# Two adaptively modulated mixer layers followed by two attention blocks

A Trainium2 kernel in Tile, and a series of changes to it. Each change is traced through the code, then its result is given.

Each of two layers runs a convolution branch, a gated linear attention and a latent attention, merges them, and ends with a normalised feed-forward part. The tensor engine multiplies weights split into two F32R parts, with PSUM results in four `mm` and four `at` slots, while the scalar and vector engines evacuate them. The modulation tiles `mod[0]` and `mod[1]` hold six rows each; `ada_start` fills two rows of `mod[0]`, and the generator behind `self.adas` computes the rest in small steps that `ada_next` places between layer 0's other work. Tile derives the waits between accesses to a tile from the order in which the code reads and writes that tile, so a read of a row of `mod` is ordered only against writes that the code has already issued.

## The inputs

The reference program's inputs, by name, type and shape:

~~~text
x: float32 [1, 256, 1024]
c: float32 [1, 1024]
ctx: float32 [1, 256, 1024]
c_ctx: float32 [1024]
w_ada: float32 [2, 1024, 6144]
b_ada: float32 [2, 6144]
w_in: float32 [2, 1024, 8928]
b_in: float32 [2, 8928]
gla_wa_f: float32 [2, 16, 512]
gla_ba_f: float32 [2, 512]
gla_wa_b: float32 [2, 16, 512]
gla_ba_b: float32 [2, 512]
gla_norm_g: float32 [2, 1024]
gla_wo: float32 [2, 1024, 1024]
mla_q_norm: float32 [2, 384]
mla_kv_norm: float32 [2, 256]
mla_wuq: float32 [2, 384, 1536]
mla_wukv: float32 [2, 256, 2048]
mla_wo: float32 [2, 1024, 1024]
conv_dw: float32 [2, 31, 1024]
conv_db: float32 [2, 1024]
conv_ln_g: float32 [2, 1024]
conv_ln_b: float32 [2, 1024]
conv_wo: float32 [2, 1024, 1024]
w_out: float32 [2, 1024, 1024]
ln1_g: float32 [2, 1024]
ln1_b: float32 [2, 1024]
ffn_wup: float32 [2, 1024, 5632]
ffn_dw: float32 [2, 3, 5632]
ffn_db: float32 [2, 5632]
ffn_wdown: float32 [2, 2816, 1024]
ln2_g: float32 [2, 1024]
ln2_b: float32 [2, 1024]
p_2: float32 [2, 1, 256, 256]
positions_2: int32 [1, 256]
w_in_sb_2: float32 [1, 1024, 3072]
w_out_sb_2: float32 [1, 1024, 1024]
w_in_dil_2: float32 [1, 1024, 4608]
w_out_dil_2: float32 [1, 512, 1024]
w_in_dsa_2: float32 [0, 1024, 3656]
w_out_dsa_2: float32 [0, 1024, 1024]
w_in_moba_2: float32 [0, 1024, 3072]
w_out_moba_2: float32 [0, 1024, 1024]
g_mix_pre_2: float32 [2, 1024]
g_mix_post_2: float32 [2, 1024]
g_ffn_pre_2: float32 [2, 1024]
g_ffn_post_2: float32 [2, 1024]
w_ff_in_2: float32 [2, 1024, 4096]
w_ff_out_2: float32 [2, 4096, 1024]
g_ple_2: float32 [2, 1024]
w_ple_gate_2: float32 [2, 1024, 1024]
w_ple_2: float32 [2, 256, 1024]
~~~

## The kernel

This version passes the check below. Parts that the changes do not touch are left out, as marked.

~~~python
from contextlib import ExitStack
from fractions import Fraction
import numpy as np
import concourse.bass as bass
from concourse import mybir
F32 = mybir.dt.float32
F32R = mybir.dt.float32r
BF16 = mybir.dt.bfloat16
I32 = mybir.dt.int32
U8 = mybir.dt.uint8
ALU = mybir.AluOpType
AF = mybir.ActivationFunctionType
AX = mybir.AxisListType
PSUM = bass.MemoryType.PSUM
P = 128
D = 1024
NK = 8
TX = 256
T2 = 512
ALPHA = 4.0 ** 0.25
EPS = 1e-6
MLA_SCALE = 192.0 ** -0.5
FFC = 22
NEG = -1.0e30
CQ, CK, CV, CR = 0, 512, 1024, 2048
CAF, CAB, CMQ, CMKV, CMKR, CCONV, CGATE = 3072, 3088, 3104, 3488, 3744, 3808, 5856
def _fm(v):
    return np.asarray(v).reshape(-1, P).T
def _ws(w, width):
    k, m = w.shape
    return w.reshape(k // P, P, m // width, width).transpose(2, 1, 0, 3).reshape(m // width, P, -1)
def _as(w, kper, width):
    k, n = w.shape
    a = w.reshape(k // (P * kper), kper, P, n // width, width)
    return a.transpose(3, 0, 2, 1, 4).reshape(-1, P, kper * width)
def _pairs(a, b):
    k = a.shape[0]
    return np.stack([a.reshape(k, -1, P), b.reshape(k, -1, P)], axis=2).reshape(k, -1)
# ... lines 39 to 70 left out
_SMALL = {"b_in": (8928,), "conv_dw": (31, 1024), "conv_db": (1024,), "conv_ln_g": (1024,), "conv_ln_b": (1024,),
          "gla_norm_g": (1024,), "mla_q_norm": (384,), "mla_kv_norm": (256,), "ln1_g": (1024,), "ln1_b": (1024,),
          "ln2_g": (1024,), "ln2_b": (1024,), "ffn_dw": (3, 5632), "ffn_db": (5632,)}
_, OFF = _small({k: np.zeros(v, np.float32) for k, v in _SMALL.items()})
# ... lines 75 to 118 left out
    for j in range(4):
        sel[32 * j, 2 * j] = sel[32 * j + 1, 2 * j + 1] = 1.0
    c["k_sel"] = sel
    return c
def pack(a):
    o = {}
    f = np.ascontiguousarray
    def put(name, arr):
        o[name] = f(arr)
    put("xT", np.concatenate([a["x"][0].T, a["ctx"][0].T], axis=1).reshape(NK, P, T2))
    put("cT", np.stack([_fm(a["c"][0]), _fm(a["c_ctx"])], axis=2).reshape(P, 16))
    put("ada", np.stack([a["w_ada"][l].reshape(NK, P, 6, D).transpose(2, 0, 1, 3) for l in range(2)]))
    put("ada0", a["w_ada"][0][:, :2048].reshape(NK, P, 2, 2, 512).transpose(3, 0, 1, 2, 4).reshape(2, NK, P, D))
    put("bada", np.concatenate([_fm(a["b_ada"][l]) for l in range(2)], axis=1))
    put("small", np.stack([_small({k: a[k][l] for k in _SMALL})[0] for l in range(2)]))
    for l in range(2):
        w = a["w_in"][l]
        put(f"wconv{l}", _ws(_pairs(w[:, CCONV:CCONV + 1024], w[:, CCONV + 1024:CCONV + 2048]), P))
        put(f"wqk{l}", _ws(_pairs(w[:, CQ:CQ + 512], w[:, CK:CK + 512]), P))
        put(f"wv{l}", _as(w[:, CV:CV + 1024], 4, 256))
        put(f"wr{l}", _ws(w[:, CR:CR + 1024], P))
        put(f"waf{l}", _ws(w[:, CAF:CAF + 32], 32))
        kr = w[:, CMKR:CMKR + 64]
        put(f"wmla{l}", _ws(np.concatenate([w[:, CMQ:CMQ + 384], w[:, CMKV:CMKV + 256], kr, kr], axis=1), P))
        put(f"wgate{l}", _ws(w[:, CGATE:CGATE + 3072], P))
        put(f"wo_gla{l}", _ws(a["gla_wo"][l], P))
        put(f"wo_mla{l}", _ws(a["mla_wo"][l], P))
        put(f"wo_conv{l}", _ws(a["conv_wo"][l], P))
        put(f"wout{l}", _ws(a["w_out"][l], P))
        uq = a["mla_wuq"][l].reshape(384, 8, 192)
        put(f"wuqn{l}", _ws(uq[:, :, :128].reshape(384, 1024), P))
        put(f"wuqr{l}", _ws(uq[:, :, 128:].reshape(384, 512), 128))
        ukv = a["mla_wukv"][l].reshape(256, 4, 2, 2, 128).transpose(0, 1, 3, 2, 4)
        put(f"wukv{l}", _ws(ukv.reshape(256, 2048), 512))
        put(f"wup{l}", _ws(_pairs(a["ffn_wup"][l][:, :2816], a["ffn_wup"][l][:, 2816:]), P))
        put(f"wdn{l}", _ws(a["ffn_wdown"][l], P))
        z = np.zeros((33, 2, 512), np.float32)
        z[0:16, 0], z[32, 0] = a["gla_wa_f"][l], a["gla_ba_f"][l]
        z[16:32, 1], z[32, 1] = a["gla_wa_b"][l], a["gla_ba_b"][l]
        put(f"wga{l}", z.reshape(33, 2, 4, P).transpose(2, 0, 1, 3))
        put(f"bv{l}", np.broadcast_to(a["b_in"][l][CV:CV + 1024], (P, 1024)))
    wi = a["w_in_sb_2"][0]
    put("sbqk", _ws(_pairs(wi[:, :1024], wi[:, 1024:2048]), P))
    put("sbv", _as(wi[:, 2048:], 2, 512))
    put("sbo", _ws(a["w_out_sb_2"][0], P))
    wd = a["w_in_dil_2"][0].reshape(1024, 3, 3, 512)
    put("dqk", np.concatenate([_ws(_pairs(wd[:, g, 0], wd[:, g, 1]), P) for g in range(3)]))
    put("dv", np.concatenate([_as(wd[:, g, 2], 2, 512) for g in range(3)]))
    put("dlo", _ws(a["w_out_dil_2"][0], 256))
    for i in range(2):
        put(f"ffi{i}", _ws(a["w_ff_in_2"][i], P))
        put(f"ffo{i}", _ws(a["w_ff_out_2"][i], P))
        put(f"plg{i}", _ws(a["w_ple_gate_2"][i], P))
        put(f"ple{i}", _ws(a["w_ple_2"][i], 512))
    put("pT", np.stack([a["p_2"][i, 0].T.reshape(2, P, TX).transpose(1, 0, 2).reshape(P, 512) for i in range(2)]))
    put("g2", np.concatenate([_fm(a[n + "_2"][i]) for i in range(2) for n in G2], axis=1))
    put("pos", a["positions_2"].astype(np.int32).reshape(2, P).T)
    for k, v in _consts().items():
        put(k, v)
    return o
class Builder:
    HP = 100000
    CAT = ((1, 2), (2, 6))
    AAT = (0, 2, 4, 6)
    AM = 1
    AF = (8, 0)
    W2 = (4, 4)
    LP = 400
    CPM = 5
    GRP = 3
    GRO = 2
    CONVS = ((0, 1, 1, 1), (1, 1, 1, 1))
    PLB = 3
    ATB = 3
    def __init__(self, tc, I, out, dump=None, upto=None):
        self.tc, self.nc, self.I, self.out = tc, tc.nc, I, out
        self.dumps = dump or {}
        self.upto = upto
        self.n = 0
    def t(self, pool, shape, dt=F32, tag=None, bufs=None):
        self.n += 1
        kw = {}
        if bufs is not None:
            kw["bufs"] = bufs
        return pool.tile(shape, dt, name=f"{tag}_{self.n}", tag=tag, **kw)
    def chunks(self, pool, n, dt, tag, k=NK, bufs=None):
        return [self.t(pool, [P, n], dt, tag, bufs or k) for _ in range(k)]
    marks = None
    def mark(self, name):
        if self.marks is not None:
            self.marks.append((int(self.nc.get_next_instruction_name()[2:]), name))
    def dump(self, name, aps):
        if name in self.dumps:
            for c, ap in enumerate(aps):
                self.nc.gpsimd.dma_start(out=self.dumps[name][:, c, :], in_=ap)
    def tmp(self, n=512, tag="tmp", bufs=2):
        return self.t(self.tp, [P, self.tw], F32, tag, bufs)[:, :n]
    def mmps(self):
        return self.t(self.pmm, [P, 512], F32, "mm")
    def atps(self):
        return self.t(self.pat, [P, 512], F32, "at") if self.pat else self.mmps()
    def bigps(self):
        return self.t(self.pbig, [P, 1024], F32, "big")
    def col(self, n=4):
        return self.t(self.tp, [P, 8], F32, "col", 8)[:, :n]
    def split(self, hi, lo, src):
        self.nc.scalar.copy(out=hi, in_=src)
        self.nc.vector.tensor_tensor(out=lo, in0=src, in1=hi.bitcast(F32), op=ALU.subtract)
    def load(self, ap, width):
        nc = self.nc
        with self.tc.high_priority(self.HP):
            wf = self.t(self.wp, [P, 1024], F32, "wf", self.wb[0])
            nc.sync.dma_start(out=wf[:, :width], in_=ap)
            wh = self.t(self.wp, [P, 1024], F32R, "wh", self.wb[1])
            wl = self.t(self.wp, [P, 1024], F32R, "wl", self.wb[1])
            nc.scalar.copy(out=wh[:, :width], in_=wf[:, :width])
            nc.vector.tensor_tensor(out=wl[:, :width], in0=wf[:, :width], in1=wh[:, :width].bitcast(F32), op=ALU.subtract)
        return wh, wl
    def mm3(self, ps, a, b, first, last):
        mm = self.nc.tensor.matmul
        mm(ps, a[0], b[0], start=first, stop=False)
        mm(ps, a[0], b[1], start=False, stop=False)
        mm(ps, a[1], b[0], start=False, stop=last)
    def ws(self, ap, k, x, c0, c1, width=P, ps=None, k0=0, first=True, last=True):
        w = self.load(ap, k * width)
        m = min(width, P)
        outs = []
        for i in range(max(1, width // P)):
            p = ps if ps is not None else self.mmps()
            for kk in range(k):
                o = kk * width + i * P
                self.mm3(p[:m, : c1 - c0], (w[0][:, o:o + m], w[1][:, o:o + m]),
                         (x[0][k0 + kk][:, c0:c1], x[1][k0 + kk][:, c0:c1]), first and kk == 0, last and kk == k - 1)
            outs.append(p)
        return outs
    def wsg(self, aps, x, c0, c1, k=NK):
        ws = [self.load(ap, k * P) for ap in aps]
        ps = [self.mmps() for _ in aps]
        for kk in range(k):
            for p, w in zip(ps, ws):
                self.mm3(p[:, : c1 - c0], (w[0][:, kk * P:kk * P + P], w[1][:, kk * P:kk * P + P]),
                         (x[0][kk][:, c0:c1], x[1][kk][:, c0:c1]), kk == 0, kk == k - 1)
        return ps
    def wsl(self, aps, x, c0, c1, group):
        group = min(group, self.GRP)
        if group:
            yield from self.wsg(aps[:group], x, c0, c1)
        for ap in aps[group:]:
            yield self.ws(ap, NK, x, c0, c1)[0]
    def as_(self, name, base, nb, x, toks, n=512, kper=2):
        pss = [self.mmps() for _ in toks]
        for b in range(nb):
            w = self.load(self.I[name][base + b], kper * n)
            for ps, tk in zip(pss, toks):
                for kk in range(kper):
                    k = b * kper + kk
                    sl = slice(tk * P, tk * P + P)
                    self.mm3(ps[:, :n], (x[0][k][:, sl], x[1][k][:, sl]),
                             (w[0][:, kk * n:kk * n + n], w[1][:, kk * n:kk * n + n]), k == 0, k == nb * kper - 1)
        return pss
    @staticmethod
    def sub(ap, off, dims):
        return bass.AP(tensor=ap.tensor, offset=ap.offset + off, ap=[ap.ap[0]] + [list(d) for d in dims])
    def pin(self):
        return self.tc.keep_in_program_order(self.nc.scalar.preload_act_table_set("natural_log_exp_and_others"))
    def tokens(self, S, n, ones, ps, o):
        for j in range(n // P):
            self.nc.tensor.matmul(ps[:, o + j:o + j + 1], S[:, j * P:(j + 1) * P], ones, start=True, stop=True)
    def spread(self, cols, n):
        ps = self.atps()
        for j in range(n // P):
            self.nc.tensor.matmul(ps[:, j * P:(j + 1) * P], self.sub(cols, j, [[0, P]]), self.ident, start=True, stop=True)
        return ps
    def rsq(self, v, m):
        r = self.col(m)
        self.nc.gpsimd.tensor_tensor(out=r, in0=v, in1=self.mhalf[:, :m], op=ALU.pow)
        return r
    def rms_cols(self, S, n, ones):
        m = n // P
        ps = self.atps()
        self.tokens(S, n, ones, ps, 0)
        v = self.col(m)
        self.nc.vector.tensor_scalar(out=v, in0=ps[:, :m], scalar1=EPS, scalar2=None, op0=ALU.add)
        return self.rsq(v, m)
    def rms_bc(self, S, n, ones):
        return self.spread(self.rms_cols(S, n, ones), n)
    def sumsq(self, S, c, src, n, sq=None):
        nc = self.nc
        if c == 0:
            nc.scalar.activation(out=S, in_=src, func=AF.Square)
        else:
            sq = self.tmp(n, "sq") if sq is None else sq
            nc.scalar.activation(out=sq, in_=src, func=AF.Square)
            nc.vector.tensor_tensor(out=S, in0=S, in1=sq, op=ALU.add)
    def ln_start(self, pool, n):
        return [self.t(pool, [P, 512], F32, x, 1)[:, :n] for x in ("lnK", "lnS", "lnQ")]
    def ln_chunk(self, st, z, c, n, prev, sq=None):
        nc = self.nc
        K, S, Q = st
        if c == 0:
            ps = self.atps()
            nc.tensor.matmul(ps[:, :n], self.ones128, z, start=True, stop=True)
            nc.scalar.copy(out=K, in_=ps[:, :n])
        nc.vector.tensor_tensor(out=z, in0=z, in1=K, op=ALU.subtract)
        if c == 1:
            nc.vector.tensor_tensor(out=S, in0=prev, in1=z, op=ALU.add)
        elif c > 1:
            nc.vector.tensor_tensor(out=S, in0=S, in1=z, op=ALU.add)
        self.sumsq(Q, c, z, n, sq)
    def ln_end(self, st, n):
        nc = self.nc
        _, S, Q = st
        m = n // P
        ps = self.atps()
        self.tokens(S, n, self.one_1024, ps, 0)
        self.tokens(Q, n, self.one_1024, ps, m)
        mean = self.atps()
        nc.tensor.matmul(mean[:, :n], self.ones1024, S, start=True, stop=True)
        a, b, v = self.col(m), self.col(m), self.col(m)
        nc.vector.tensor_copy(out=a, in_=ps[:, :m])
        nc.vector.scalar_tensor_tensor(out=b, in0=a, scalar=-1.0, in1=a, op0=ALU.mult, op1=ALU.mult)
        nc.vector.scalar_tensor_tensor(out=v, in0=ps[:, m:2 * m], scalar=EPS, in1=b, op0=ALU.add, op1=ALU.add)
        return mean, self.spread(self.rsq(v, m), n)
    def ln_apply(self, z, mean, r, n):
        nc = self.nc
        nc.vector.tensor_tensor(out=z, in0=z, in1=mean[:, :n], op=ALU.subtract)
        nc.vector.tensor_tensor(out=z, in0=z, in1=r[:, :n], op=ALU.mult)
    def ada_next(self):
        next(self.adas, None)
    def ada_start(self, half, pool):
        ps = self.mmps()
        for k in range(NK):
            wa = self.t(pool, [P, 1024], F32, "wa", 16)
            with self.tc.high_priority(self.HP):
                self.nc.sync.dma_start(out=wa, in_=self.I["ada0"][half, k])
            self.ada_mm(ps[:, :256], k, [wa[:, j * 256:j * 256 + 256] for j in range(4)])
        self.ada_end(ps, 2, 0, 0, half * 4)
    def ada_steps(self, l, which):
        ps = self.mmps()
        for k in range(NK):
            w = []
            for v in range(2):
                with self.tc.high_priority(self.HP):
                    wf = self.t(self.wp, [P, 1024], F32, "wf", self.wb[0])
                    self.nc.sync.dma_start(out=wf, in_=self.I["ada"][l, which + v, k])
                w += [wf[:, 0:512], wf[:, 512:1024]]
            self.ada_mm(ps, k, w)
            if k < NK - 1:
                yield
        self.ada_end(ps, 4, l, which, 0)
        yield
    def ada_mm(self, ps, k, w):
        for j in range(4):
            self.nc.tensor.matmul(ps[j * 32:j * 32 + 32], self.cf[:, k, :], w[j], start=k == 0, stop=k == NK - 1, skip_group_check=True)
    def ada_end(self, ps, nm, l, which, c0):
        nc = self.nc
        ms = self.tmp(nm * P, "sq")
        nc.scalar.copy(out=ms, in_=ps[:, :nm * P])
        pt = self.atps()
        for m in range(nm):
            nc.tensor.matmul(self.sub(pt, 2 * m, [[2 * nm, 4], [1, 2]]), ms[:, m * P:(m + 1) * P], self.sel, start=True, stop=True)
        for v in range(2):
            dst = self.mod[l][:, which + v, c0:c0 + 2 * nm, :]
            src = pt[:, v * 4 * nm:(v + 1) * 4 * nm].rearrange("p (c s) -> p c s", s=2)
            bias = self.sub(self.bada, l * 48 + (which + v) * 8 + c0, [[1, 2 * nm], [0, 2]])
            nc.vector.scalar_tensor_tensor(out=dst, in0=src, scalar=1.0 if which + v in (1, 4) else 0.0, in1=bias, op0=ALU.add, op1=ALU.add)
    def modcol(self, l, which, c, s):
        return self.mod[l][:, which, c, s:s + 1]
    def sm(self, l, name, c=0):
        o = OFF[name] + c
        return self.small[l][:, o:o + 1]
    def fold(self, l, which, lg, g, b):
        nc = self.nc
        f = self.t(self.cp, [P, 2, NK, 2], F32, "fold", 2)
        sc, sh = self.mod[l][:, which + 1], self.mod[l][:, which]
        gg = self.sub(self.small[lg], OFF[g], [[1, NK], [0, 2]])
        bb = self.sub(self.small[lg], OFF[b], [[1, NK], [0, 2]])
        nc.vector.tensor_tensor(out=f[:, 0], in0=sc, in1=gg, op=ALU.mult)
        nc.vector.tensor_tensor(out=f[:, 1], in0=sc, in1=bb, op=ALU.mult)
        nc.vector.tensor_tensor(out=f[:, 1], in0=f[:, 1], in1=sh, op=ALU.add)
        return f
    def affine(self, hi, lo, src, scale, bias, streams):
        nc = self.nc
        n = TX * streams
        v = self.tmp(n)
        for s in range(streams):
            sl = slice(s * TX, s * TX + TX)
            nc.scalar.activation(out=v[:, sl], in_=src[:, sl], func=AF.Identity, scale=scale(s), bias=bias(s))
        self.split(hi[:, :n], lo[:, :n], v)
# ... lines 408 to 434 left out
    def conv_post(self, l, cv, st, streams):
        nc = self.nc
        n = TX * streams
        mean, r = self.ln_end(st, n)
        for c in range(NK):
            self.ln_apply(cv[c], mean, r, n)
        for c in range(NK):
            nc.scalar.activation(out=cv[c], in_=cv[c], func=AF.Silu, scale=self.sm(l, "cg", c), bias=self.sm(l, "cb", c))
# ... lines 443 to 462 left out
    def gla_r(self, l, h, r, c, n):
        ps = self.ws(self.I[f"wr{l}"][c], NK, h, 0, n)[0]
        self.nc.scalar.activation(out=r[c], in_=ps[:, :n], func=AF.Silu, bias=self.sm(l, "b_r", c), scale=1.0)
    def gla_af(self, l, h, zt):
        nc = self.nc
        ps = self.ws(self.I[f"waf{l}"][0], NK, h, 0, T2, width=32)[0]
        nc.gpsimd.memset(zt[32:33, :], 1.0)
        nc.scalar.activation(out=zt[0:32, :], in_=ps[:32, :], func=AF.Identity, bias=self.small[l][0:32, OFF["b_af"]:OFF["b_af"] + 1], scale=1.0)
    def gla_qk(self, l, hd, pq, pk, need_ctx):
        nc = self.nc
        qk = self.t(self.gp, [P, 2, T2], F32, "qk", 2)
        nq = T2 if need_ctx else TX
        nc.vector.tensor_scalar(out=qk[:, 0, :nq], in0=pq[:, :nq], scalar1=self.sm(l, "b_q", hd), scalar2=128.0 ** -0.5, op0=ALU.add, op1=ALU.mult)
        nc.scalar.activation(out=qk[:, 1, :], in_=pk, func=AF.Identity, bias=self.sm(l, "b_k", hd), scale=1.0)
        return qk
# ... lines 478 to 541 left out
    def gla_units(self, l, hd, qk, zt, need_ctx):
        wga = self.t(self.gp, [33, 2, P], F32, "wga", 2)
        self.nc.sync.dma_start(out=wga, in_=self.I[f"wga{l}"][hd])
        pin = self.pin()
        c = self.gla_unit(l, hd, 1, qk, zt, wga, need_ctx, pin)
        x = self.gla_unit(l, hd, 0, qk, zt, wga, True, pin)
        return c, x
    def gla_finish(self, l, hd, units, v, r, need_ctx):
# ... lines 550 to 566 left out
        S = self.tmp(n, "S", 1)
        for e in range(2):
# ... lines 569 to 579 left out
            nc.vector.scalar_tensor_tensor(out=r[c], in0=o[:, :n], scalar=self.sm(l, "glag", c), in1=r[c], op0=ALU.mult, op1=ALU.mult)
        rs = self.rms_bc(S, n, self.one_256)
        for e in range(2):
            c = hd * 2 + e
            nc.vector.tensor_tensor(out=r[c], in0=r[c], in1=rs[:, :n], op=ALU.mult)
    def rope(self, x, perm, cos, sin):
        nc = self.nc
        ps = self.atps()
        nc.tensor.matmul(ps[:, :TX], perm, x, start=True, stop=True)
        u = self.tmp(TX)
        nc.vector.tensor_tensor(out=u, in0=ps[:, :TX], in1=sin, op=ALU.mult)
        nc.vector.tensor_tensor(out=x, in0=x, in1=cos, op=ALU.mult)
        nc.vector.tensor_tensor(out=x, in0=x, in1=u, op=ALU.add)
    def mla_latents(self, l, h, lat, lo, hi, pool=None):
# ... lines 594 to 598 left out
        S = self.t(pool, [P, n], F32, "lS") if pool else self.tmp(n, "S", 1)
        for c in range(lo, hi):
# ... lines 601 to 604 left out
            us.append(u)
        rs = self.rms_bc(S, n, ones)
        for c in range(lo, hi):
            u = us[c - lo]
            nc.vector.scalar_tensor_tensor(out=u, in0=u, scalar=self.sm(l, g, c - lo), in1=rs[:, :n], op0=ALU.mult, op1=ALU.mult)
            self.split(lat[0][c][:, :n], lat[1][c][:, :n], u)
    def mla_kr(self, l, h, kr):
        ps = self.ws(self.I[f"wmla{l}"][5], NK, h, 0, T2)[0]
        self.nc.scalar.activation(out=kr, in_=ps, func=AF.Identity, bias=self.sm(l, "b_mla", 5), scale=1.0)
        self.rope(kr[:, 0:TX], self.perm, self.axial[:, 0:TX], self.axial[:, TX:T2])
# ... lines 615 to 650 left out
    def mla_probs(self, pr_, kr, u):
        nc = self.nc
        e, s, qc = u
        (qns, qr), (kns, _) = pr_
        es = slice(e * 64, e * 64 + 64)
        k0, nk = (0, T2) if s == 0 else (TX, TX)
        q = slice(s * TX + qc * P, s * TX + qc * P + P)
        sc = self.atps()[:, :nk]
        nc.tensor.matmul(sc, qns[e][:, q], kns[e][:, k0:k0 + nk], start=True, stop=False)
        nc.tensor.matmul(sc, qr[es, q], kr[es, k0:k0 + nk], start=False, stop=True)
        return self.softmax(sc, nk, MLA_SCALE)
# ... lines 662 to 681 left out
    def mla(self, l, lat, kr, y, conv):
# ... lines 683 to 685 left out
        def flush(n):
            while len(wait) > n:
                self.mla_values(*wait.pop(0), st, y, nq)
        for p in range(4):
# ... lines 690 to 693 left out
            for i, u in enumerate(units):
# ... lines 695 to 697 left out
                if l == 0 and i in self.AAT:
                    self.ada_next()
                if i in self.CAT[len(units) // 8]:
                    conv(self.CONVS[1][p])
# ... lines 702 to 704 left out
    def softmax(self, sc, n, scale):
        nc = self.nc
        st = self.col(4)
        nc.vector.tensor_reduce(out=st[:, 0:1], in_=sc, axis=AX.X, op=ALU.max)
        nc.vector.tensor_scalar(out=st[:, 1:2], in0=st[:, 0:1], scalar1=-scale, scalar2=None, op0=ALU.mult)
        pr = self.tmp(n, "ffu", 3)
        nc.scalar.activation(out=pr, in_=sc, func=AF.Exp, bias=st[:, 1:2], scale=scale, accum_out=st[:, 2:3])
        nc.vector.reciprocal(out=st[:, 3:4], in_=st[:, 2:3])
        nc.vector.tensor_scalar(out=pr, in0=pr, scalar1=st[:, 3:4], scalar2=None, op0=ALU.mult)
        return pr
    def merge(self, l, b, name, h, y, mg, n, first, hook):
        nc = self.nc
        for m in range(NK):
# ... lines 718 to 721 left out
            if l == 0 and m < self.AM:
                self.ada_next()
            pw = self.ws(self.I[f"{name}{l}"][m], NK, y, 0, n)[0]
            if first:
# ... lines 726 to 729 left out
    def splitall(self, pool, src, n):
        hi = self.chunks(pool, n, F32R, "yh", bufs=11)
        lo = self.chunks(pool, n, F32R, "yl", bufs=11)
        for c in range(NK):
            self.split(hi[c], lo[c], src[c])
        return hi, lo
    def gated(self, l, ps, c, which, streams):
        u = self.tmp(TX * streams)
        for s in range(streams):
            sl = slice(s * TX, s * TX + TX)
            self.nc.scalar.activation(out=u[:, sl], in_=ps[:, sl], func=AF.Identity, scale=self.modcol(l, which, c, s))
        return u
    def layer(self, l, x_src, h):
# ... lines 743 to 747 left out
        yp = lp.enter_context(tc.tile_pool(name=f"y{l}", bufs=1))
# ... lines 749 to 754 left out
        self.cvp = cs.enter_context(tc.tile_pool(name=f"cv{l}", bufs=1, side="right"))
        cst = self.ln_start(self.tp, n)
        left = list(range(NK))
        def conv_steps():
            for c in left:
                self.mark(f"conv{l}")
                for u in self.conv_proj(l, h, cv, cst, c, ns):
                    if u is None:
                        yield
                with tc.high_priority(-self.LP):
                    self.conv_taps(l, u, cv, cst, c, ns)
                yield
        steps = conv_steps()
        def conv(n=2):
            for _ in range(n):
                next(steps, None)
        lq = ExitStack()
        lk = ExitStack()
        kp = lk.enter_context(tc.tile_pool(name=f"kv{l}", bufs=1, side="right"))
        lat = [[None] * 3 + self.chunks(kp, T2, F32R, f"lat{x}", 2) for x in "hl"]
        kr = self.t(kp, [P, T2], F32, "kr")
        with tc.tile_pool(name=f"gla{l}", bufs=1) as self.gp:
# ... lines 777 to 780 left out
            def qk(hd):
                self.mark(f"glap{l}")
                pq = self.ws(self.I[f"wqk{l}"][2 * hd], NK, h, 0, nq)[0]
                pk = self.ws(self.I[f"wqk{l}"][2 * hd + 1], NK, h, 0, T2)[0]
                return self.gla_qk(l, hd, pq, pk, ctx)
            def units(hd, q):
                self.mark(f"gla{l}")
                return self.gla_units(l, hd, q, zt, ctx)
            def vv(hd):
                self.mark(f"glap{l}")
                return self.gla_v(l, h, hd)
            def fin(hd, u, v):
                self.mark(f"glaf{l}")
                self.gla_finish(l, hd, u, v, r, ctx)
            def rr(*cs_):
                self.mark(f"glap{l}")
                for c in cs_:
                    self.gla_r(l, h, r, c, n)
            self.gla_af(l, h, zt)
            q = qk(0)
            for hd in range(4):
                u = units(hd, q)
                v = vv(hd)
                rr(2 * hd, 2 * hd + 1)
                if hd < 3:
                    q = qk(hd + 1)
                else:
                    self.mark(f"mlalat{l}")
                    self.mla_latents(l, h, lat, 3, 5)
                    self.mla_kr(l, h, kr)
                for _ in range(self.CONVS[0][hd]):
                    conv()
                fin(hd, u, v)
            self.dump(f"ygla{l}", r)
        ys = lq.enter_context(tc.tile_pool(name=f"ym{l}", bufs=1))
        ym = self.chunks(ys, n, F32, "ym")
        with tc.tile_pool(name=f"lat{l}", bufs=1) as ap:
            for c in range(3):
                for i, x in enumerate("hl"):
                    lat[i][c] = self.t(ap, [P, n], F32R, f"latq{x}", 3)
            self.mark(f"mlalat{l}")
            with tc.tile_pool(name=f"ls{l}", bufs=1) as sp:
                self.mla_latents(l, h, lat, 0, 3, sp)
            with tc.tile_pool(name=f"mla{l}", bufs=1) as self.ap:
                self.mla(l, lat, kr, ym, conv)
            self.dump(f"ymla{l}", ym)
        lk.close()
        ysp = lq.enter_context(tc.tile_pool(name=f"ys{l}", bufs=1))
        self.mark(f"splitg{l}")
        y = self.splitall(ysp, r, n)
        mg = r
        self.mark(f"mergeg{l}")
        def convs(m):
            if m % 3 == 1:
                conv()
                self.mark(f"mergeg{l}")
        def post(m):
            if m == self.CPM:
                self.mark(f"convpost{l}")
                self.conv_post(l, cv, cst, ns)
                self.mark(f"mergem{l}")
        self.merge(l, 0, "wo_gla", h, y, mg, n, True, convs)
        self.mark(f"splitm{l}")
        y = self.splitall(ysp, ym, n)
        self.mark(f"mergem{l}")
        self.merge(l, 1, "wo_mla", h, y, mg, n, False, post)
        self.dump(f"yconv{l}", cv)
        cs.close()
        self.mark(f"splitc{l}")
        y = self.splitall(ysp, cv, n)
        self.mark(f"mergec{l}")
        self.merge(l, 2, "wo_conv", h, y, mg, n, False, lambda m: None)
        self.mark(f"wout{l}")
        y = self.splitall(ysp, mg, n)
        z = self.chunks(yp, n, F32, "R")
        st = self.ln_start(self.tp, n)
        for c, ps in enumerate(self.wsl([self.I[f"wout{l}"][c] for c in range(NK)], y, 0, n, 4)):
            u = self.gated(l, ps, c, 2, ns)
            nc.vector.scalar_tensor_tensor(out=z[c], in0=x_src(c), scalar=ALPHA, in1=u, op0=ALU.mult, op1=ALU.add)
            self.ln_chunk(st, z[c], c, n, z[0])
        lq.close()
        if l == 1:
            self.xs.close()
        self.mark(f"ln1_{l}")
        mean, rs = self.ln_end(st, n)
        f = self.fold(l, 3, l, "l1g", "l1b")
        h2 = self.new_h()
        for c in range(NK):
            self.ln_apply(z[c], mean, rs, n)
            self.affine(h2[0][c], h2[1][c], z[c], lambda s: f[:, 0, c, s:s + 1], lambda s: f[:, 1, c, s:s + 1], ns)
        for c in range(NK):
            nc.scalar.activation(out=z[c], in_=z[c], func=AF.Identity, scale=self.sm(l, "l1g", c), bias=self.sm(l, "l1b", c))
        self.dump(f"x1_{l}", z)
        zz = self.chunks(yp, n, F32, "M")
        st = self.ln_start(self.tp, n)
        step = 8 if l == 0 else 11
        with tc.tile_pool(name=f"ff{l}", bufs=1) as fp:
            parts = [(a, min(a + step, FFC)) for a in range(0, FFC, step)]
            hid = {}
            def up(i):
                a, b = parts[i]
                k = b - a
                hd = (self.chunks(fp, n, F32R, "fh", k, 2 * step), self.chunks(fp, n, F32R, "fl", k, 2 * step))
                hid[i] = hd
                gen = self.wsl([self.I[f"wup{l}"][j] for j in range(2 * a, 2 * b)], h2, 0, n, 4 if i == 0 else 0)
                for j in range(a, b):
                    uv = []
                    for q in range(2):
                        ps = next(gen)
                        if l == 0 and j % 8 < self.AF[0] and q:
                            self.ada_next()
                        c = q * 22 + j
                        u = self.tmp(n, "ffu", 3)
                        nc.scalar.activation(out=u, in_=ps[:, :n], func=AF.Identity, scale=self.sm(l, "fdw", c * 3 + 1), bias=self.sm(l, "fdb", c))
                        u2 = u.rearrange("p (s t) -> p s t", t=TX)
                        p2 = ps[:, :n].rearrange("p (s t) -> p s t", t=TX)
                        for k, o, i0 in ((0, slice(1, TX), slice(0, TX - 1)), (2, slice(0, TX - 1), slice(1, TX))):
                            nc.vector.scalar_tensor_tensor(out=u2[:, :, o], in0=p2[:, :, i0], scalar=self.sm(l, "fdw", c * 3 + k),
                                                           in1=u2[:, :, o], op0=ALU.mult, op1=ALU.add)
                        uv.append(u)
                    nc.scalar.activation(out=uv[0], in_=uv[0], func=AF.Silu)
                    nc.vector.tensor_tensor(out=uv[1], in0=uv[0], in1=uv[1], op=ALU.mult)
                    self.split(hd[0][j - a], hd[1][j - a], uv[1])
            def down(i):
                a, b = parts[i]
                for c in range(NK):
                    ps = self.mmps()
                    for k0 in range(a, b, 8):
                        k1 = min(k0 + 8, b)
                        self.ws(self.I[f"wdn{l}"][c][:, k0 * P:k1 * P], k1 - k0, hid[i], 0, n, ps=ps, k0=k0 - a, first=k0 == a, last=k1 == b)
                    if l == 0 and c < self.AF[1]:
                        self.ada_next()
                    u = self.gated(l, ps, c, 5, ns)
                    if i == 0:
                        nc.vector.scalar_tensor_tensor(out=zz[c], in0=z[c], scalar=ALPHA, in1=u, op0=ALU.mult, op1=ALU.add)
                    else:
                        nc.vector.tensor_tensor(out=zz[c], in0=zz[c], in1=u, op=ALU.add)
                    if i == len(parts) - 1:
                        self.ln_chunk(st, zz[c], c, n, zz[0])
            self.mark(f"ffn{l}")
            up(0)
            for i in range(len(parts)):
                if i + 1 < len(parts):
                    up(i + 1)
                down(i)
        self.mark(f"ln2_{l}")
        mean, rs = self.ln_end(st, n)
        xs = self.xs if l == 0 else self.es
        xp = xs.enter_context(tc.tile_pool(name=f"x{l}", bufs=1, side="right"))
        out_x = self.chunks(xp, TX, F32, "x")
        h3 = None
        if l == 0:
            f = self.fold(1, 0, 0, "l2g", "l2b")
            h3 = self.new_h()
            for c in range(NK):
                self.ln_apply(zz[c], mean, rs, n)
                self.affine(h3[0][c], h3[1][c], zz[c], lambda s: f[:, 0, c, s:s + 1], lambda s: f[:, 1, c, s:s + 1], 2)
            for c in range(NK):
                nc.scalar.activation(out=out_x[c], in_=zz[c][:, :TX], func=AF.Identity, scale=self.sm(l, "l2g", c), bias=self.sm(l, "l2b", c))
        else:
            self.hp, self.hw = self.es.enter_context(tc.tile_pool(name="u", bufs=1, side="right")), TX
            u, S = h3 = self.new_h(), self.stat()
            for c in range(NK):
                self.ln_apply(zz[c], mean, rs, n)
                nc.scalar.activation(out=out_x[c], in_=zz[c], func=AF.Identity, scale=self.sm(l, "l2g", c), bias=self.sm(l, "l2b", c))
                self.enter(out_x, 0, S, u, c)
        self.dump(f"x2_{l}", out_x)
        lp.close()
        return h3, out_x
    def gcol(self, g, c):
        return self.g2[:, g * 8 + c:g * 8 + c + 1]
    def enter(self, hx, g, S, u, c):
        nc = self.nc
        nc.scalar.activation(out=u[0][c], in_=hx[c], func=AF.Copy, scale=self.gcol(g, c))
        nc.vector.scalar_tensor_tensor(out=u[1][c], in0=hx[c], scalar=self.gcol(g, c), in1=u[0][c].bitcast(F32), op0=ALU.mult, op1=ALU.subtract)
        self.sumsq(S, c, hx[c], TX)
    def factor(self, S):
        cols = self.rms_cols(S, TX, self.one_1024)
        ps = self.spread(cols, TX)
        r = self.t(self.tp, [P, TX], F32, "fac", 1)
        self.nc.scalar.copy(out=r, in_=ps[:, :TX])
        return cols, r
    def post(self, hx, g, yt, rs, c):
        nc = self.nc
        u = yt[c]
        nc.vector.scalar_tensor_tensor(out=u, in0=u, scalar=self.gcol(g, c), in1=rs[:, :TX], op0=ALU.mult, op1=ALU.mult)
        nc.vector.tensor_tensor(out=hx[c], in0=hx[c], in1=u, op=ALU.add)
    def take(self, yt, c, ps, S, scale=None):
        nc = self.nc
        if scale is None:
            nc.scalar.copy(out=yt[c], in_=ps[:, :TX])
        else:
            nc.vector.tensor_tensor(out=yt[c], in0=ps[:, :TX], in1=scale, op=ALU.mult)
        self.sumsq(S, c, yt[c], TX)
    def new_h(self):
        k = NK if self.hw == T2 else 2 * NK
        return self.chunks(self.hp, self.hw, F32R, "hh", bufs=k), self.chunks(self.hp, self.hw, F32R, "hl", bufs=k)
    def stat(self):
        return self.t(self.hp, [P, TX], F32, "S2", 2)
    def sb_mixer(self, u, o, S):
        nc, tc = self.nc, self.tc
        v = self.t(self.mp, [P, 2, 1024], F32, "sv")
        gen = self.wsl([self.I["sbqk"][c] for c in range(16)], u, 0, TX, 4)
        fac = None
        def qk(c):
            nonlocal fac
            q = self.t(self.mp, [P, TX], F32, "sq_", 3)
            k = self.t(self.mp, [P, TX], F32, "sk_", 3)
            pq = next(gen)
            if fac is None:
                fac = self.factor(S)
            nc.vector.scalar_tensor_tensor(out=q, in0=pq[:, :TX], scalar=0.125, in1=fac[1], op0=ALU.mult, op1=ALU.mult)
            nc.vector.tensor_tensor(out=k, in0=next(gen)[:, :TX], in1=fac[1], op=ALU.mult)
            return q, k
# ... lines 995 to 1020 left out
        def values(c, a):
            po = self.atps()
            for kc in range(2):
                for e in range(2):
                    es = slice(e * 64, e * 64 + 64)
                    vs = slice(c * P + e * 64, c * P + e * 64 + 64)
                    if kc == 0:
                        nc.tensor.matmul(po[es, 0:TX], v[:, 0, vs], a[:, e, 0:TX], start=True, stop=False, skip_group_check=True)
                    else:
                        nc.tensor.matmul(po[es, P:TX], v[:, 1, vs], a[:, e, TX:TX + P], start=False, stop=True, skip_group_check=True)
            self.split(o[0][c], o[1][c], po[:, :TX])
# ... lines 1032 to 1043 left out
    def angles(self):
        nc = self.nc
        V = nc.vector
        with self.tc.tile_pool(name="ang", bufs=1) as p:
# ... lines 1048 to 1102 left out
        def proj(qk, j):
            nonlocal fac
            x = qk[:, j // 2, j % 2, :]
            ps = next(gen)
            if fac is None:
                fac = self.factor(S)
            if j % 2 == 0:
                nc.vector.scalar_tensor_tensor(out=x, in0=ps[:, :TX], scalar=0.125, in1=fac[1], op0=ALU.mult, op1=ALU.mult)
            else:
                nc.vector.tensor_tensor(out=x, in0=ps[:, :TX], in1=fac[1], op=ALU.mult)
            self.rope(x, self.dperm, cos, sin)
# ... lines 1114 to 1176 left out
    def block2(self, i, hx, u, S):
        nc, tc = self.nc, self.tc
        gi = i * 5
        I = self.I
        with tc.tile_pool(name=f"b{i}", bufs=1) as bp:
# ... lines 1182 to 1185 left out
            ob = op.enter_context(tc.tile_pool(name=f"o{i}", bufs=1))
# ... lines 1187 to 1193 left out
            with tc.tile_pool(name=f"m{i}", bufs=1) as self.mp:
# ... lines 1195 to 1206 left out
            self.mark(f"postA{i}")
            rs = self.rms_bc(Sy, TX, self.one_1024)
            u, S = self.new_h(), self.stat()
            for c in range(NK):
                self.post(hx, gi + 1, yt, rs, c)
                self.enter(hx, gi + 2, S, u, c)
            self.dump(f"bm{i}", hx)
# ... lines 1214 to 1219 left out
            with tc.tile_pool(name=f"f{i}", bufs=1) as fp:
# ... lines 1221 to 1241 left out
            self.mark(f"postF{i}")
            rs = self.rms_bc(Sy, TX, self.one_1024)
            u, S = self.new_h(), self.stat()
            for c in range(NK):
                self.post(hx, gi + 3, yt, rs, c)
                self.enter(hx, gi + 4, S, u, c)
            self.dump(f"bf{i}", hx)
# ... lines 1249 to 1268 left out
    def build(self):
# ... lines 1270 to 1272 left out
        pool = lambda name, **k: es.enter_context(tc.tile_pool(name=name, bufs=1, **k))
        cp = self.cp = pool("const")
        self.pmm = es.enter_context(tc.tile_pool(name="pmm", bufs=4, space=PSUM))
        pat = ExitStack()
        self.pat = pat.enter_context(tc.tile_pool(name="pat", bufs=4, space=PSUM))
        hs = ExitStack()
        self.wp, self.wb = hs.enter_context(tc.tile_pool(name="w", bufs=1)), (4, 3)
        self.hp, self.hw = hs.enter_context(tc.tile_pool(name="h", bufs=1)), T2
        self.tp, self.tw = hs.enter_context(tc.tile_pool(name="tp", bufs=1)), T2
        def const(name, dt, key):
            a = I[key]
            tl = self.t(cp, list(a.shape), dt, name)
            if dt in (U8, BF16):
                with tc.tile_pool(name=f"{name}_f", bufs=1) as fp:
# ... lines 1287 to 1292 left out
        def ones(rows, cols, v, name):
            tl = self.t(cp, [rows, cols], F32, name)
            nc.gpsimd.memset(tl, v)
            return tl
# ... lines 1297 to 1318 left out
        with tc.tile_pool(name="start", bufs=1, side="right") as sp:
            def half(i):
                self.ada_start(i, sp)
                for c in range(i * 4, i * 4 + 4):
                    x = self.t(sp, [P, T2], F32, "x", 8)
                    with tc.high_priority(self.HP):
                        nc.sync.dma_start(out=x, in_=I["xT"][c])
                    self.affine(h[0][c], h[1][c], x, lambda s: self.modcol(0, 1, c, s), lambda s: self.modcol(0, 0, c, s), 2)
            half(0)
            half(1)
        def xt(c):
            x = self.tmp(T2, "ffu", 3)
            nc.sync.dma_start(out=x, in_=I["xT"][c])
            return x
# ... lines 1333 to 1370 left out
        self.pbig = es.enter_context(tc.tile_pool(name="pbig", bufs=2, space=PSUM))
# ... lines 1372 to 1374 left out
def kernel(**inputs):
# ... lines 1376 to 1380 left out
    ins = {n: nc.dram_tensor(n, a.shape, mybir.dt.from_np(a.dtype), kind="ExternalInput").ap() for n, a in arrays.items()}
    out = nc.dram_tensor("out", (P, NK, TX), F32, kind="ExternalOutput").ap()
# ... lines 1383 to 1388 left out
~~~

## The check

Each version is built for the chip and then run in the instruction-level simulator with its race detector on. The run must end, and the outputs must be finite and agree with the reference within bounds. A version can fail by a data race (a PSUM bank conflict among them), a semaphore race, a deadlock, NaN or inf, wrong values, a read of memory that it has not written, or a refusal by the build. The simulator fills memory that was never written with NaN and refuses most reads of bytes that still belong to an earlier tile. Tile gives a tile its slot at its first write; tiles of one tag take their slots in the order in which the code first writes them, while other ready work may be reordered; a deadlock over slots is found when the kernel is built.

## Change 1, to the kernel above

~~~diff
--- before.py
+++ after.py
@@ -181,7 +181,8 @@
     CAT = ((1, 2), (2, 6))
     AAT = (0, 2, 4, 6)
     AM = 1
-    AF = (8, 0)
+    AF = (3, 0)
+    FILL = (((2, 2, 2), (2, 2, 2)), ((0, 0, 0), (0, 0, 0)))
     W2 = (4, 4)
     LP = 400
     CPM = 5
@@ -325,10 +326,14 @@
         elif c > 1:
             nc.vector.tensor_tensor(out=S, in0=S, in1=z, op=ALU.add)
         self.sumsq(Q, c, z, n, sq)
-    def ln_end(self, st, n):
+    def fill(self, n):
+        for _ in range(n):
+            self.ada_next()
+    def ln_end(self, st, n, fill=(0, 0, 0)):
         nc = self.nc
         _, S, Q = st
         m = n // P
+        self.fill(fill[0])
         ps = self.atps()
         self.tokens(S, n, self.one_1024, ps, 0)
         self.tokens(Q, n, self.one_1024, ps, m)
@@ -338,7 +343,11 @@
         nc.vector.tensor_copy(out=a, in_=ps[:, :m])
         nc.vector.scalar_tensor_tensor(out=b, in0=a, scalar=-1.0, in1=a, op0=ALU.mult, op1=ALU.mult)
         nc.vector.scalar_tensor_tensor(out=v, in0=ps[:, m:2 * m], scalar=EPS, in1=b, op0=ALU.add, op1=ALU.add)
-        return mean, self.spread(self.rsq(v, m), n)
+        r = self.rsq(v, m)
+        self.fill(fill[1])
+        r = self.spread(r, n)
+        self.fill(fill[2])
+        return mean, r
     def ln_apply(self, z, mean, r, n):
         nc = self.nc
         nc.vector.tensor_tensor(out=z, in0=z, in1=mean[:, :n], op=ALU.subtract)
@@ -862,7 +871,7 @@
         if l == 1:
             self.xs.close()
         self.mark(f"ln1_{l}")
-        mean, rs = self.ln_end(st, n)
+        mean, rs = self.ln_end(st, n, self.FILL[l][0])
         f = self.fold(l, 3, l, "l1g", "l1b")
         h2 = self.new_h()
         for c in range(NK):
@@ -924,7 +933,7 @@
                     up(i + 1)
                 down(i)
         self.mark(f"ln2_{l}")
-        mean, rs = self.ln_end(st, n)
+        mean, rs = self.ln_end(st, n, self.FILL[l][1])
         xs = self.xs if l == 0 else self.es
         xp = xs.enter_context(tc.tile_pool(name=f"x{l}", bufs=1, side="right"))
         out_x = self.chunks(xp, TX, F32, "x")
~~~

The change lowers the first entry of `AF` to 3 and makes `ln_end` call `ada_next` at three points, with counts from a new table `FILL`. Two things are to be checked: whether the `at` slots suffice when `ada_end` takes `pt` while `ps`, `mean` or the `spread` result is live, and whether all `ada_steps` groups write `mod` before its readers in both layers.

The `at` tag has four slots. `ln_end` takes `ps`, `mean` and the `spread` result, and `ada_end` adds `pt`. Layer 0 reaches the first `ln_end` that is given a `FILL` entry after 16 calls in `mla` and 3 in `merge`. The fills make calls 20-21, 22-23 and 24-25; with eight calls to a group, only call 24 runs `ada_end`, after `spread`. Its `pt` is the fourth tile, and its readers follow at once inside `ada_end`. In the second such `ln_end`, the calls are 35-40, and `ada_end` falls on 40, again in the last fill. Neither `pt` waits for a reader of `mean` or `rs`.

`up` makes 9 calls, 26 to 34, and call 32 ends the fourth group. The total is 16 + 3 + 6 + 9 + 6 = 40, exactly five groups: two for `mod[0]`, three for `mod[1]`. Call 16 ends `mod[0]`'s second group before `gated` reads row 2. Call 40 comes before `ln_end` returns, so `fold(1, 0, 0, "l2g", "l2b")` and every layer 1 reader follow all writes. `FILL[1]` is all zeros and adds no call there.

Verdict: it passes the check.

Result: the version passed the check.

## Change 2, on top of change 1

~~~diff
--- before.py
+++ after.py
@@ -181,7 +181,7 @@
     CAT = ((1, 2), (2, 6))
     AAT = (0, 2, 4, 6)
     AM = 1
-    AF = (3, 0)
+    AF = (8, 0)
     FILL = (((2, 2, 2), (2, 2, 2)), ((0, 0, 0), (0, 0, 0)))
     W2 = (4, 4)
     LP = 400
@@ -343,11 +343,7 @@
         nc.vector.tensor_copy(out=a, in_=ps[:, :m])
         nc.vector.scalar_tensor_tensor(out=b, in0=a, scalar=-1.0, in1=a, op0=ALU.mult, op1=ALU.mult)
         nc.vector.scalar_tensor_tensor(out=v, in0=ps[:, m:2 * m], scalar=EPS, in1=b, op0=ALU.add, op1=ALU.add)
-        r = self.rsq(v, m)
-        self.fill(fill[1])
-        r = self.spread(r, n)
-        self.fill(fill[2])
-        return mean, r
+        return mean, self.spread(self.rsq(v, m), n)
     def ln_apply(self, z, mean, r, n):
         nc = self.nc
         nc.vector.tensor_tensor(out=z, in0=z, in1=mean[:, :n], op=ALU.subtract)
~~~

The change restores the first entry of `AF` to 8 and removes the second and third `fill` calls from `ln_end`, keeping the first. Two things are to be checked: whether the calls of `ada_next` left in layer 0 finish every `ada_steps` group before `mod` is read, and whether any call made after `self.adas` is exhausted leaves the kernel's state unchanged.

Before the first `ln_end` of layer 0 that is given a `FILL` entry, `mla` makes 16 calls (four entries of `AAT` for each of four p) and the three `merge` calls make 3. `fill[0]` adds calls 20 and 21. With `AF[0]` at 8, `j % 8 < self.AF[0]` holds for all 22 values of j, so `up` makes calls 22 to 43. A group takes eight calls, and five groups cover rows 2 to 5 of `mod[0]` and the six rows of `mod[1]`. Groups end at calls 8, 16, 24, 32 and 40. Call 16 precedes the `gated` after `wout`; call 40 falls in `up` at j = 18, before `fold(1, 0, 0, "l2g", "l2b")` and all of layer 1. Each reader follows its writer.

Calls 41 to 43 in `up` and 44 and 45 in the second such `ln_end` come after the last group. Each is `next(self.adas, None)`, which returns its default on an exhausted iterator and issues no instruction, tile or DMA. The nested `self.spread(self.rsq(v, m), n)` emits the same `rsq` and `spread` in the same order, so nothing else changes.

Verdict: it passes the check.

Result: the version passed the check.

## Change 3, on top of change 2

~~~diff
--- before.py
+++ after.py
@@ -181,7 +181,7 @@
     CAT = ((1, 2), (2, 6))
     AAT = (0, 2, 4, 6)
     AM = 1
-    AF = (8, 0)
+    AF = (3, 0)
     FILL = (((2, 2, 2), (2, 2, 2)), ((0, 0, 0), (0, 0, 0)))
     W2 = (4, 4)
     LP = 400
~~~

The change lowers the first entry of `AF` from 8 to 3, while `ln_end` keeps only its `fill(fill[0])` call. Two things are to be checked: whether the `mm` tile held by `ada_steps` across its yields leaves slots for the matmuls around it, and whether the `ada_next` calls in layer 0 add up to every `ada_end` whose columns of `mod[1]` layer 1 reads.

`pmm` has `bufs=4`. `wsl` caps its grouped tiles at `GRP = 3`, and `ada_steps` holds one `ps` at a time, because a group's tile is read by `ada_end` before the next group calls `mmps`. At the start of `up(0)` that is 3 + 1 = 4 tiles for 4 slots, and the later `ws` calls take one tile each. This place holds.

Layer 0 makes 16 calls in `mla`, 3 in `merge` and 2 in the first `ln_end` that is given a `FILL` entry. `up` makes 9 (j = 0-2, 8-10, 16-18), and the second such `ln_end` makes 2; entries 1 and 2 of each `FILL` tuple are never consumed by `ln_end`. The sum is 32. At eight calls a group, exactly four groups reach their `ada_end`. Two of them serve rows 2 to 5 of `mod[0]`, which `gated` and `fold` need after the first 19 calls.

That leaves two for `mod[1]`, which has three row pairs. `fold(1, 0, 0, "l2g", "l2b")` reads rows 0 and 1, and layer 1 reads rows 2 to 5 through `gated` and `fold`. `FILL[1]` is zero, so one pair is read with no write before it.

Verdict: it reads memory that it has not written, or goes out of bounds.

Result: the version read memory that it had not written, or went out of bounds.

~~~text
RuntimeError: Attempt to read data for sbuf tensor mod1_12_94 (id: 17) accessed memory that's uninitialized
~~~
